# A change to a kernel

A Trainium2 kernel in Tile. Each change is traced through the code before it is run; then its result is given, and at the end why.

## The inputs

From the reference program:

~~~python
D_MODEL = 2048
BATCH = 1
SEQ = 256
DEPTH = 1
N_MIXERS = 2
HEAD_DIM = 128
GDN_QK_HEADS = D_MODEL // HEAD_DIM
GDN_V_HEADS = 2 * GDN_QK_HEADS
GDN_CONV = 4
GDN_CHUNK = 64
GDN_DQK = GDN_QK_HEADS * HEAD_DIM
GDN_DV = GDN_V_HEADS * HEAD_DIM
GDN_CONV_CH = 2 * GDN_DQK + GDN_DV
GDN_IN = GDN_CONV_CH + GDN_DV + 2 * GDN_V_HEADS
NSA_Q_HEADS = D_MODEL // HEAD_DIM
NSA_KV_HEADS = NSA_Q_HEADS // 4
NSA_GROUP = NSA_Q_HEADS // NSA_KV_HEADS
N_BRANCH = 3
CMP_LEN = 32
CMP_STRIDE = 16
SLC_LEN = 64
SLC_TOP = 16
WINDOW = 512
NSA_QBLOCK = 64
NSA_DQ = NSA_Q_HEADS * HEAD_DIM
NSA_DKV = NSA_KV_HEADS * HEAD_DIM
NSA_IN = NSA_DQ + 6 * NSA_DKV + NSA_Q_HEADS * N_BRANCH
_FF_RAW = -(-8 * D_MODEL // 3)
D_FF = -(-_FF_RAW // 256) * 256
ROPE_THETA = 10000.0
POS_OFFSET_MAX = 32768
LN_EPS = 1e-5
NORM_EPS = 1e-6
ALPHA_DN = (2 * DEPTH) ** 0.25
BETA_DN = (8 * DEPTH) ** -0.25
CHUNK = 64
CONV_WIDTH = D_MODEL
CONV_K = 3
SSM_WIDTH = D_MODEL // 2
SSM_GROUP = 16
SSM_STATE = 64
def setup_inputs(seed=0):
    out = dict(first_inputs(seed))
    for name, value in second_inputs(seed + 1).items():
        if name != "x":
            out[name + "_2"] = value
    return out
def setup_inputs(seed=0):
    import zlib
    import numpy as np
    out = dict(_drawn_inputs(seed))
    spreads = {}
    factors = {'mod_b': 4.884,
     'ln_b': 3.617,
     'gdn_norm_w': 3.353,
     'norm_g_2': 5.887,
     'a_re_2': 64.0,
     'a_im_2': 64.0,
     'log_dt_2': 64.0,
     'b_re_2': 64.0,
     'b_im_2': 64.0,
     'c_re_2': 64.0,
     'c_im_2': 64.0,
     'b_glu_2': 200.0,
     'final_g_2': 22.039,
     'd_skip_2': 4.817,
     'w_glu_2': 7.005,
     'w_out_b_2': 4.262}
    for name, (base, spread) in spreads.items():
        noise = np.random.default_rng([zlib.crc32(name.encode()), seed]).standard_normal(out[name].shape)
        drawn = base * np.exp(spread * noise) if base else spread * noise
        out[name] = __import__('jax').numpy.asarray(drawn.astype(out[name].dtype))
    for name, factor in factors.items():
        out[name] = (out[name] * factor).astype(out[name].dtype)
    return out
~~~

## The kernel

This version passes the check below. Parts that the changes do not touch are left out, as marked.

~~~python
import math
from contextlib import ExitStack
import numpy as np
import concourse.bass as bass
import concourse.tile as tile
from concourse import mybir
F32 = mybir.dt.float32
F32R = mybir.dt.float32r
I32 = mybir.dt.int32
AF = mybir.ActivationFunctionType
OP = mybir.AluOpType
T = 256
D = 2048
KD = D // 128
NQK = 16
NV = 32
NG = 8
HG = NV // NG
DFF = 5632
KF = DFF // 128
U = 4
ALPHA = 2.0 ** 0.25
LN_EPS = 1e-5
# ... lines 24 to 30 stand in the diff
    return [("z", 64 + HG * g + i) for i in range(HG)]
# ... lines 32 to 38 stand in the diff
KO = 14
OGB = 8
QKB = 8
BVB = 12
MAB = 4
FG = KF // 2
IN2 = {"v": 0, "bg": 16, "cg": 32, "za": 48, "u": 64, "zb": 72, "ga": 80, "gb": 96}
FFN_KO = [("gu", f + h * KF) for f in range(KO // 2) for h in range(2)]
TWO_KO = [IN2["u"] + i for i in range(8)] + [IN2[n] + f for f in range(2) for n in ("v", "cg", "bg", "za")][:6]
def plan():
    units = []
    def add(blocks):
        for i in range(0, len(blocks), U):
            units.append(blocks[i:i + U])
# ... lines 53 to 59 stand in the diff
    outer("gu", [ft for _, ft in FFN_KO])
    for g in range(2):
        f0 = KO // 2 if g == 0 else FG
        add([("gu", kt, f + h * KF) for f in range(f0, FG * (g + 1)) for h in range(2) for kt in range(KD)])
        add([("gd", kt, ft) for ft in range(KD) for kt in range(FG * g, FG * (g + 1))])
    outer("wi", TWO_KO)
    add([("wi", kt, IN2[n] + f) for f in range(1, 16) for n in ("v", "cg", "bg", "za")
         if IN2[n] + f not in TWO_KO for kt in range(KD)])
    add([b for f in range(8) for b in [("wg", kt, f) for kt in range(8)]
         + [("wi", kt, IN2["zb"] + f) for kt in range(KD)]])
    add([b for f in range(16) for b in [("wi", kt, IN2["ga"] + f) for kt in range(KD)]
         + [("wa", kt, f) for kt in range(16)] + [("wi", kt, IN2["gb"] + f) for kt in range(KD)]
         + [("wb", kt, f) for kt in range(8)]])
    add([("wo", kt, f) for f in range(16) for kt in range(16)])
    return units
def rsqrt(nc, pool, dst, src, n, name):
    i = pool.tile([128, 8], I32, tag="rsi", name=name + "i")[:, :n]
    h = pool.tile([128, 8], F32, tag="rsh", name=name + "h")[:, :n]
    t = pool.tile([128, 8], F32, tag="rst", name=name + "t")[:, :n]
    y = pool.tile([128, 8], F32, tag="rsy", name=name + "y")[:, :n]
    v = nc.vector
    v.tensor_scalar(i, src.bitcast(I32), 1, None, op0=OP.logical_shift_right)
    v.tensor_scalar(y.bitcast(I32), i, -1.0, 1597463007.0, op0=OP.mult, op1=OP.add)
    v.tensor_scalar(h, src, -0.5, None, op0=OP.mult)
    for k in range(3):
        v.tensor_tensor(t, y, y, op=OP.mult)
        v.tensor_tensor(t, t, h, op=OP.mult)
        v.scalar_tensor_tensor(dst if k == 2 else y, t, 1.5, y, op0=OP.add, op1=OP.mult)
# ... lines 88 to 96 left out
    X, N, P, I = view(x), view(n), view(p), view(i)
# ... lines 98 to 107 left out
    v.tensor_scalar(I, I, 23, None, op0=OP.logical_shift_left)
    v.scalar_tensor_tensor(dst, P, 1.0, I.bitcast(F32), op0=OP.add, op1=OP.mult)
# ... lines 110 to 112 left out
    def tile(self, shape, dtype, name=None):
        v = self.t[:shape[0], self.i, :int(np.prod(shape[1:]))]
        self.i += 1
        return v if dtype == F32 else v.bitcast(dtype)
class Timed:
    def __init__(self, eng, name, K):
        self.eng, self.name, self.K = eng, name, K
# ... lines 120 to 131 left out
    def __init__(self, gen, low, t, free=False):
        self.gen, self.low, self.ready, self.free = gen, low, t, free
class Kernel:
# ... lines 135 to 139 left out
        self.slots, self.slot_of, self.nslot = [0.0] * 5, {}, 0
# ... lines 141 to 144 left out
        self.wpool = pool(name="wpool", bufs=1)
        self.big = pool(name="big", bufs=1)
# ... lines 147 to 150 left out
        self.raw, self.hl = {}, {}
# ... lines 152 to 154 left out
        self.m_open = []
        self.nfront = 0
        self.alive = {}
    def load_to(self, n):
        n = min(n, len(self.units))
        while self.loaded < n:
            u = self.loaded
            nb = len(self.units[u])
            r = self.wpool.tile([128, U, 128], F32, tag="raw", name="raw", bufs=self.RAW)
            w = self.A["w"]
            src = bass.AP(tensor=w.tensor, offset=w.offset + int(self.off[u]),
# ... lines 166 to 169 left out
    def split_to(self, n):
        n = min(n, len(self.units))
        while self.split_done < n:
# ... lines 173 to 181 left out
            eng = self.nc.vector if vec <= max(now, self.t["gpsimd"]) + 0.12 + c * 0.0022 else self.nc.gpsimd
# ... lines 183 to 198 left out
    def mm3(self, ps, key, xh, xl, start, stop):
        h, l = self.block(key)
        t = self.nc.tensor
        t.matmul(ps, lhsT=h, rhs=xh, start=start, stop=False, skip_group_check=True)
        t.matmul(ps, lhsT=h, rhs=xl, start=False, stop=False, skip_group_check=True)
        t.matmul(ps, lhsT=l, rhs=xh, start=False, stop=stop, skip_group_check=True)
    def job(self, ps, name, ft, kts, xh, xl, clear=True):
        for i, kt in enumerate(kts):
            self.mm3(ps, (name, kt, ft), xh(kt), xl(kt), clear and i == 0, i == len(kts) - 1)
# ... lines 208 to 212 left out
        after = max([self.there.get(x, 0.0) for x in names[name == "tensor":]])
# ... lines 214 to 238 left out
    def add(self, gen, low=False, free=False):
        self.gens.append(Side(gen, low, self.t["tensor"], free))
    def front(self, gen):
        self.gens.insert(self.nfront, Side(gen, False, self.t["tensor"]))
        self.nfront += 1
# ... lines 244 to 275 left out
    def ahead(self, dst, src, eng=None):
# ... lines 277 to 280 left out
    def get(self, tag, n):
        while self.alive.get(tag, 0) >= n:
            yield None
        self.alive[tag] = self.alive.get(tag, 0) + 1
        rel = self.released.setdefault(tag, [0.0] * n)
        t = rel.pop(0)
        if self.cur and t > self.cur.ready:
            self.at(t)
            yield 1
    def put(self, tag, k=1):
        self.alive[tag] -= k
        self.released[tag] += [self.cur.ready if self.cur else self.t["tensor"]] * k
    def flag(self, key):
        self.flags[key] = self.cur.ready if self.cur else self.t["tensor"]
    def wait(self, *keys):
        while not all(k in self.flags for k in keys):
            yield None
        t = max([self.flags[k] for k in keys], default=0.0)
        if t > self.cur.ready:
            self.at(t)
            yield 1
    def need(self, *keys):
        self.idle(lambda: all(k in self.flags for k in keys), keys)
        self.t["tensor"] = max(self.t["tensor"], *[self.flags[k] for k in keys])
    def ps_m(self, shape=(128, 2, T), name="psm", readers=1):
        if len(self.m_open) >= 3:
            self.idle(lambda: self.m_open[0][0] <= 0, "ps_m")
            self.m_open.pop(0)
        self.m_open.append([readers])
        return self.psum.tile(list(shape), F32, tag="m", name=name, bufs=3)
    def ps_done(self, e):
        if e:
            e[0] -= 1
    def ps_s(self, shape=(128, 512), name="pss"):
        p = self.psum.tile(list(shape), F32, tag="s", name=name, bufs=5)
        self.slot_of = {n: i for n, i in self.slot_of.items() if i != self.nslot % 5}
        self.slot_of[p[:].tensor.name] = self.nslot % 5
        self.nslot += 1
        return p
# ... lines 320 to 322 left out
    def constants(self):
        nc, A, c = self.nc, self.A, self.const
        def get(name, shape, eng=None):
            t = c.tile(shape, F32, name="c_" + name)
            (eng or nc.scalar).dma_start(t[:], A[name])
            return t
        self.cvec = get("cvec", [128, KD])
        self.modb = get("modb", [128, 6, KD])
        self.ident = get("ident", [128, 128])
        self.mask = get("mask", [128, 128])
        nc.vector.tensor_scalar(self.mask[:], self.mask[:], 8192.0, -8192.0, op0=OP.mult, op1=OP.add)
        self.convw = get("convw", [128, 64, 4])
        self.small = get("small", [128, 1])
# ... lines 336 to 339 left out
        self.lng = get("lng", [128, 2, KD])
        self.lnb = get("lnb", [128, 2, KD])
        self.gains = get("gains", [128, 2, KD])
        self.convw2 = get("convw2", [128, 16, 3])
        self.s5d = get("s5d", [128, 8])
        self.bglu = get("bglu", [128, 8])
        nc.vector.tensor_scalar(self.bglu[:], self.bglu[:], 0.5, None, op0=OP.mult)
# ... lines 347 to 352 stand in the diff
        nc.scalar.activation(self.cond[:], self.cvec[:], AF.Silu)
        self.modv = c.tile([128, 6, KD], F32, name="modv")
        nc.vector.tensor_scalar(self.modb[:, 1], self.modb[:, 1], 1.0, None, op0=OP.add)
# ... lines 356 to 358 left out
    def modulate(self, sp):
# ... lines 360 to 362 left out
        def load(i):
            kt, q = divmod(i, 4)
            if kt < KD:
                m = sp.tile([128, 4, 256], F32, tag="mod", name="mod", bufs=9)
                mods[i] = m, self.ahead(m[:], self.A["moda"][kt, :, 4 * q:4 * q + 4])
                if q == 3:
                    xs[kt] = sp.tile([128, T], F32, tag="x", name="x", bufs=3)
# ... lines 370 to 373 left out
        for kt in range(KD):
# ... lines 375 to 392 left out
            x = xs.pop(kt)
            g.tensor_tensor(two[0][:], two[0][:], acc[1][:], op=OP.add)
            yield 1
            ps = self.ps_s((128, 2, 128))
            for s in range(2):
                for i, a in enumerate((acc[0], two[0])):
                    nc.tensor.matmul(ps[:, s], lhsT=a[:, 128 * s:128 * s + 128], rhs=self.ones[:],
                                     start=i == 0, stop=i == 1, skip_group_check=True)
            mv = self.modv
# ... lines 402 to 430 stand in the diff
        self.bv, self.E, self.cols = {}, {}, {}
        self.Mt, self.At, self.kg, self.TT, self.md = {}, {}, {}, {}, {}
        self.bgd = self.dram.tile([NV, T], F32, name="bgd")
        self.bgc = self.const.tile([128, 2, 64], F32, name="bgc")
        self.egl = self.const.tile([128, NV], F32, name="egl")
        self.egc1 = self.const.tile([128, NV], F32, name="egc1")
# ... lines 437 to 454 stand in the diff
        self.add(self.modulate(sp))
        for n, kts in enumerate(START_K):
            self.need(*[("h", kt) for kt in kts])
            if n == len(START_K) - 1:
                exp_exact(nc, sp, self.nal, self.nal, ([128, NV], lambda t: t[:]), "e2")
# ... lines 460 to 462 left out
                self.gp = gctx.enter_context(tc.tile_pool(name="gdn", bufs=1))
                self.add(self.gemv((2, 3, 4, 5)), low=True)
                for g in range(NG):
                    self.add(self.g_decay(g))
# ... lines 467 to 478 stand in the diff
            self.front(self.consumer(kind, ft, ps[:, 0], self.m_open[-1]))
    def hold(self, tag, n):
        for _ in self.get(tag, n):
            assert False, tag
    def consumer(self, kind, ft, ps, ent):
        if kind == "ba":
            return self.gates(ps, ent)
        if kind in "kq":
            return self.conv_qk(ps, ent, ft, kind, ft % 16)
        return self.conv_v(ps, ent, ft) if kind == "v" else self.z_gate(ps, ent, ft - 64)
    def conv_qk(self, ps, ent, ft, kind, i):
        if i not in self.qk:
            self.qk[i] = None
            yield from self.get("qk", QKB)
            self.qk[i] = self.qkp.tile([128, 2, T], F32, tag="qk", name="qk", bufs=QKB)
# ... lines 494 to 510 left out
    def conv_v(self, ps, ent, ft):
# ... lines 512 to 517 left out
        yield from self.wait("gates")
# ... lines 519 to 529 left out
    def z_gate(self, ps, ent, h):
        g, i = divmod(h, HG)
        if i == 0 and g not in self.og:
            yield from self.get("og", OGB)
            self.og[g] = self.ogp.tile([128, HG, T], F32, tag="og", name="og", bufs=OGB)
# ... lines 535 to 544 left out
        raw = scr[0:64, 28:32].rearrange("p a b -> p (a b)")
# ... lines 546 to 572 left out
        v.tensor_tensor(x, x, self.bcast(self.nal, 2, NV), op=OP.mult)
# ... lines 574 to 595 left out
    def g_decay(self, g):
        nc = self.nc
        yield from self.wait("rows", ("kq", g - 1) if g else "rows")
        E = self.gp.tile([128, HG, 2, 128], F32, tag="E", name="E")
        b = self.bgd
        src = bass.AP(tensor=b.tensor, offset=b[:].offset + HG * g * T, ap=[[0, 128], [1, HG * T]])
# ... lines 602 to 614 left out
    def g_kq(self, g):
# ... lines 616 to 618 left out
        yield from self.wait(*[(k, q0 + i) for k in "kq" for i in range(2)])
        yield from self.get("cols", 5)
        yield from self.get("sq", 1)
        sq = self.gp.tile([128, 2, 2, T], F32, tag="sq", name="sq")
# ... lines 623 to 636 left out
        yield from self.wait("gates")
        cl = self.gp.tile([128, 4, HG, 2], F32, tag="cl", name="cl", bufs=5)
        hs = slice(HG * g, HG * g + HG)
        for s in range(2):
            rk = r[:, s, 0, :, None].to_broadcast([128, 2, 2])
# ... lines 642 to 661 left out
        EB = self.gp.tile([128, HG, 2, 128], F32, tag="sq", name="EB")
# ... lines 663 to 665 left out
        yield from self.wait(("E", g))
# ... lines 667 to 671 left out
        for i in range(2):
            qk = self.qk[q0 + i]
# ... lines 674 to 703 left out
    def g_solve(self):
# ... lines 705 to 723 left out
        for g in range(NG):
# ... lines 725 to 729 left out
            yield from self.wait(("kq", g))
# ... lines 731 to 754 left out
    def relayout(self, g):
        yield from self.get("TT", 1)
        TT = self.gp.tile([128, 8, 64], F32, tag="TT", name="TT")
        for b in range(2):
            src = bass.AP(tensor=self.xd.tensor, offset=self.xd[:].offset + b * 4096,
# ... lines 760 to 764 left out
    def g_chain(self, g):
# ... lines 766 to 768 left out
        yield from self.wait(("solve", g), ("chain", g - 1) if g else ("solve", g), *[("v", h) for h in hs])
# ... lines 770 to 778 left out
        for s in range(2):
            rr = [self.bv[h][:, s] for h in hs]
# ... lines 781 to 832 left out
        sq = gp.tile([128, 2, HG, 128], F32, tag="sq", name="osq")
# ... lines 834 to 838 left out
        f = gp.tile([128, 2, HG], F32, tag="of", name="of")
# ... lines 840 to 853 left out
        yield from self.wait(*[("z", h) for h in hs])
        og = self.og[g]
# ... lines 856 to 866 left out
    def gemv(self, vecs, chunk=256, kb=2):
# ... lines 868 to 880 left out
        for i, (vec, c, k) in enumerate(jobs):
# ... lines 882 to 898 left out
            p = self.ps_s((128, n, 128))
            for j in range(n):
                nc.tensor.matmul(p[:, j], lhsT=acc[:, j * 128:(j + 1) * 128], rhs=self.ones[:],
                                 start=True, stop=True)
            w = slice(n * c, n * c + n)
            v.tensor_tensor(self.modv[:, vec, w], p[:, :, 0], self.modb[:, vec, w], op=OP.add)
            if c == D // chunk - 1:
                self.flag(("mod", vec))
    def gdn_out(self):
        nc = self.nc
# ... lines 909 to 926 stand in the diff
            nc.sync.dma_start(t[:], self.A["xt"][:, 4 * q:4 * q + 4])
            yield 1
            yield 1
            v.tensor_scalar(t[:], t[:], ALPHA, None, op0=OP.mult)
            self.flag(("x", q))
# ... lines 932 to 1019 stand in the diff
    def ffn(self):
# ... lines 1021 to 1037 stand in the diff
            ah = fp.tile([128, FG, T], F32R, name="ah")
            al = fp.tile([128, FG, T], F32R, name="al")
            def act(f, ps, ent):
                yield from self.get("sg", 3)
                sg = fp.tile([128, T], F32, tag="sg", name="sg", bufs=3)
# ... lines 1043 to 1045 left out
                yield 1
                nc.scalar.activation(ah[:, f % FG], sg[:], AF.Copy)
                v.tensor_tensor(al[:, f % FG], sg[:], ah[:, f % FG].bitcast(F32), op=OP.subtract)
# ... lines 1049 to 1059 stand in the diff
            for g in range(2):
# ... lines 1061 to 1076 stand in the diff
        v, g = nc.vector, nc.gpsimd
        sc = Scratch(self.ogp.tile([128, 4, T], F32, tag="og", name="ang", bufs=OGB), 0)
        col = lambda name: pool.tile([128, 32], F32, tag="s5" + name, name="s5" + name)
# ... lines 1080 to 1086 left out
        are, aim = prm[:, 0], prm[:, 1]
# ... lines 1088 to 1173 left out
    def s5_scan(self, pool):
# ... lines 1175 to 1181 left out
        for part in range(2):
            t = pool.tile([128, 4, T], F32, tag="tab", name="btf", bufs=4)
            tf = t[:].rearrange("p a b -> p (a b)")
            nc.sync.dma_start(tf, self.s5bt[part].rearrange("p f c -> p (f c)"))
            hf = bth[:, part].rearrange("p f c -> p (f c)")
# ... lines 1187 to 1189 left out
        self.tab, self.py = {}, {}
# ... lines 1191 to 1193 left out
                t = pool.tile([128, 4, T], F32, tag="tab", name="tab", bufs=4)
# ... lines 1195 to 1198 left out
        for f in range(8):
            yield from self.wait(("u", f), *([("y", f - 1)] if f > 1 else []))
            if f + 1 < 8:
                yield from self.wait(*([("y", f - 1)] if f else []))
                table(f + 1)
            for r in range(4):
                self.add(self.s5_tile(pool, f, r))
                yield from self.wait(("s5", 4 * f + r - 1) if f or r else ("u", f))
    def s5_tile(self, pool, f, r):
# ... lines 1208 to 1213 left out
        for part in range(2):
            h, l = self.bth[rows, part, f], self.btl[rows, part, f]
            for i, (w, x) in enumerate(((h, self.uh), (h, self.ul), (l, self.uh))):
                nc.tensor.matmul(p[:, part], lhsT=w, rhs=x[rows, f], start=i == 0 and part == 0, stop=i == 2,
                                 skip_group_check=True)
# ... lines 1219 to 1247 left out
        u = self.uf[:, f]
# ... lines 1249 to 1251 left out
        nc.scalar.activation(t1, u, AF.Square)
        v.tensor_scalar(t1, t1, 0.044715, 1.0, op0=OP.mult, op1=OP.add)
        tt(v, t1, t1, u, OP.mult)
        nc.scalar.activation(t2, t1, AF.Tanh, scale=math.sqrt(2 / math.pi))
        v.scalar_tensor_tensor(u, t2, 1.0, u, op0=OP.add, op1=OP.mult)
        self.put("sx")
        self.flag(("y", f))
        yield 1
# ... lines 1260 to 1297 stand in the diff
            nc.scalar.activation(p[:], ps[:, 0], AF.Copy)
            v.tensor_tensor(p[:], p[:], ps[:, 1], op=OP.mult)
            ent[0] = 0
            yield 1
            acc = self.ya[f // 4][:, f % 4]
            nc.scalar.activation(acc, p[:], AF.Copy, scale=self.convw2[:, f, 2:3])
# ... lines 1304 to 1306 left out
            self.put("pc")
            self.flag(("cv", f))
            yield 1
        def conv_gate(f, ps, ent):
            yield from self.wait(("cv", f))
            yield from self.get("sz", 2)
            sz = sp.tile([128, T], F32, tag="sz", name="sz", bufs=2)
# ... lines 1314 to 1318 left out
            nc.gpsimd.tensor_tensor(acc, acc, sz[:], op=OP.mult)
            self.put("sz")
            self.flag(("ya", f))
# ... lines 1322 to 1335 stand in the diff
                    continue
                ps = self.ps_m()
                for h in range(2):
                    self.job(ps[:, h], "wi", IN2[names[h]] + f, range(KD), hk, lk)
                self.front((conv_in if w == 0 else conv_gate)(f, ps, self.m_open[-1]))
        self.need(*[("y", f) for f in range(8)])
        ybh = sp.tile([128, 8, T], F32R, tag="bth", name="ybh")
        ybl = sp.tile([128, 8, T], F32R, tag="btl", name="ybl")
        for q in range(2):
            w = slice(4 * q, 4 * q + 4)
            nc.scalar.activation(ybh[:, w], self.uf[:, w], AF.Copy, scale=0.5)
            v.scalar_tensor_tensor(ybl[:, w], self.uf[:, w], 0.5, ybh[:, w].bitcast(F32),
                                   op0=OP.mult, op1=OP.subtract)
        y2h = tp.tile([128, 8, T], F32R, tag="uh", name="y2h")
        y2l = tp.tile([128, 8, T], F32R, tag="ul", name="y2l")
        def glu(f, ps, ent):
            t = sp.tile([128, 2, T], F32, tag="glu", name="glu", bufs=2)
# ... lines 1353 to 1371 left out
        with tc.tile_pool(name="last", bufs=1) as lp:
# ... lines 1373 to 1381 left out
            def gated(f, w, ps, ent):
# ... lines 1383 to 1393 left out
                nc.scalar.activation(mh[:, f], t[:], AF.Copy, scale=0.5)
                v.scalar_tensor_tensor(ml[:, f], t[:], 0.5, mh[:, f].bitcast(F32), op0=OP.mult, op1=OP.subtract)
                self.put("gt", 2)
                self.flag(("m", f))
                yield 1
            for f in range(16):
                ps = self.ps_m()
                self.job(ps[:, 0], "wi", IN2["ga"] + f, range(KD), hk, lk)
                self.job(ps[:, 1], "wa", f, range(16), lambda k: yah[:, k], lambda k: yal[:, k])
                self.front(gated(f, 0, ps, self.m_open[-1]))
                ps = self.ps_m()
                self.job(ps[:, 0], "wi", IN2["gb"] + f, range(KD), hk, lk)
                self.job(ps[:, 1], "wb", f, range(8), lambda k: y2h[:, k], lambda k: y2l[:, k])
# ... lines 1407 to 1430 stand in the diff
    with ExitStack() as ctx:
        ctx.enter_context(tc.manual_schedule())
        K = Kernel(ctx, tc, A, stop, dbg)
        K.gvp = ctx.enter_context(tc.tile_pool(name="gvp", bufs=1))
        K.cpool = ctx.enter_context(tc.tile_pool(name="cpool", bufs=2))
        K.ogp = ctx.enter_context(tc.tile_pool(name="ogp", bufs=1))
        K.constants()
        K.gdn()
        if stop == "gdn":
            K.drain()
            for g in range(NG):
# ... lines 1442 to 1456 left out
def blocks_of(inp):
    src = {n: np.asarray(inp[k])[0] for n, k in
# ... lines 1459 to 1466 left out
        for i, (name, kt, ft) in enumerate(u):
# ... lines 1468 to 1527 left out
~~~

## The check

Each version is built for the chip and then run in the instruction-level simulator with its race detector on. The run must end, and the outputs must be finite and agree with the reference within bounds. A version can fail by a data race, a semaphore race, a deadlock, NaN or inf, wrong values, a read of memory that it has not written, or a refusal by the build. The simulator fills memory that was never written with NaN and refuses most reads of bytes that still belong to an earlier tile. Tile gives a tile its slot at its first write; tiles of one tag take their slots in the order in which the code first writes them, while other ready work may be reordered; a deadlock over slots is found when the kernel is built. The race detector takes semaphore waits and drains, with what follows from them, as order. Queue order serves between TensorE's matmuls and transposes, except in the row-tile case below; on another engine it does not order a compute instruction's write after an earlier compute instruction's read, whatever the distance. It also counts as data races, when nothing orders them, two engines on one PSUM bank and 32-partition quadrant, reads included; two matmuls from different row tiles of one tiling mode into one bank and quadrant; and two Pool instructions in which different Q7 cores both read or both write the same 16 partitions, the cores being counted from each operand's start partition. A wait on an engine's compute instruction covers its earlier compute instructions. Most reads of SBUF or PSUM bytes last written under another tensor's name are refused, padding included.

## Change 1, to the kernel above

~~~diff
--- before.py
+++ after.py
@@ -24,7 +24,7 @@
 NORM_EPS = 1e-6
 MAGIC = 12582912.0
 def kq_tiles(g):
-    return [("k", 16 + 2 * g + i) for i in range(2)] + [("q", 2 * g + i) for i in range(2)]
+    return [t for i in range(2) for t in (("k", 16 + 2 * g + i), ("q", 2 * g + i))]
 def v_tiles(g):
     return [("v", 32 + HG * g + i) for i in range(HG)]
 def z_tiles(g):
@@ -32,7 +32,8 @@
 LEAD = 3
 ZLEAD = 7
 START_K = ((0, 1), (2, 3), (4, 5, 6, 7), (8, 9, 10, 11), (12, 13, 14, 15))
-START = [("ba", 96)] + [t for g in range(LEAD) for t in kq_tiles(g)] + [t for g in range(ZLEAD) for t in z_tiles(g)]
+START = [t for g in range(LEAD) for t in kq_tiles(g)] + [t for g in range(ZLEAD) for t in z_tiles(g)]
+START = [[("ba", 96)]] + [START[i:i + 2] for i in range(0, len(START), 2)]
 REST = []
 for _g in range(NG):
     REST += (kq_tiles(_g) if _g >= LEAD else []) + v_tiles(_g) + (z_tiles(_g) if _g >= ZLEAD else [])
@@ -53,7 +54,7 @@
     def outer(name, fts):
         for kt in range(KD):
             add([(name, kt, ft) for ft in fts])
-    add([("gi", kt, ft) for kts in START_K for _, ft in START for kt in kts])
+    add([("gi", kt, ft) for kts in START_K for tiles in START for _, ft in tiles for kt in kts])
     add([("gi", kt, ft) for _, ft in REST for kt in range(KD)])
     for a in (0, 16):
         add([("go", kt, ft) for ft in range(KD) for kt in range(a, a + 16)])
@@ -347,6 +348,7 @@
         self.s5r = c.tile([128, 32], F32, name="s5r")
         self.s5tab = self.dram.tile([8, 2, 128, 4, T], F32, name="s5tab")
         self.s5bt = self.dram.tile([2, 128, 8, 128], F32, name="s5bt")
+        self.sums = c.tile([128, 4], F32, name="sums")
         self.ones = c.tile([128, 128], F32, name="ones")
         nc.vector.memset(self.ones[:], 1.0)
         self.cond = c.tile([128, KD], F32, name="cond")
@@ -402,29 +404,26 @@
             for s in (1, 0):
                 v.tensor_tensor(mv[:, s, kt:kt + 1], ps[:, 1 - s, 0:1], self.modb[:, s, kt:kt + 1], op=OP.add)
             sc, sh = mv[:, 1, kt:kt + 1], mv[:, 0, kt:kt + 1]
-            nc.scalar.activation(self.hh[:, kt], x[:], AF.Identity, bias=sh, scale=sc)
+            nc.scalar.activation(self.hk(kt), x[:], AF.Identity, bias=sh, scale=sc)
             hf = sp.tile([128, T], F32, tag="hf", name="hf", bufs=2)
             v.tensor_scalar(hf[:], x[:], sc, sh, op0=OP.mult, op1=OP.add)
-            v.tensor_tensor(self.hl_[:, kt], hf[:], self.hh[:, kt].bitcast(F32), op=OP.subtract)
+            v.tensor_tensor(self.lk(kt), hf[:], self.hk(kt).bitcast(F32), op=OP.subtract)
             self.flag(("h", kt))
             yield 1
-    def gather(self, i, ps, ent, first, last):
-        kind, ft = START[i]
-        dst = self.place[i]
+    def gather(self, tiles, dst, ps, ent, first, last):
         if first:
             self.nc.scalar.activation(dst, ps, AF.Copy)
         else:
             self.nc.vector.tensor_tensor(dst, ps, dst, op=OP.add)
         self.ps_done(ent)
         if last:
-            yield 1
-            yield from self.consumer(kind, ft, dst, None)
+            for i, (kind, ft) in enumerate(tiles):
+                self.front(self.consumer(kind, ft, dst[:, i], None))
+            yield 1
     def gdn(self):
         nc, tc = self.nc, self.tc
-        self.hh = self.big.tile([128, KD, T], F32R, tag="acth", name="hh")
-        self.hl_ = self.big.tile([128, KD, T], F32R, tag="actl", name="hl")
-        hk = lambda k: self.hh[:, k]
-        lk = lambda k: self.hl_[:, k]
+        self.acts("x")
+        hk, lk = self.hk, self.lk
         gctx = self.gctx = ExitStack()
         self.qkp = gctx.enter_context(tc.tile_pool(name="qkp", bufs=1))
         self.og, self.qk, self.place = {}, {}, []
@@ -437,18 +436,18 @@
         for g in list(range(ZLEAD)) + [NG - 1]:
             self.hold("og", OGB)
             self.og[g] = self.ogp.tile([128, HG, T], F32, tag="og", name="og", bufs=OGB)
-        for kind, ft in START:
+        for tiles in START:
+            kind, ft = tiles[0]
             if kind == "ba":
-                self.place.append(self.og[NG - 1][:, 0])
+                self.place.append(self.og[NG - 1][:, 0:1])
             elif kind == "z":
                 g, i = divmod(ft - 64, HG)
-                self.place.append(self.og[g][:, i])
+                self.place.append(self.og[g][:, i:i + 2])
             else:
                 i = ft % 16
-                if i not in self.qk:
-                    self.hold("qk", QKB)
-                    self.qk[i] = self.qkp.tile([128, 2, T], F32, tag="qk", name="qk", bufs=QKB)
-                self.place.append(self.qk[i][:, 0 if kind == "k" else 1])
+                self.hold("qk", QKB)
+                self.qk[i] = self.qkp.tile([128, 2, T], F32, tag="qk", name="qk", bufs=QKB)
+                self.place.append(self.qk[i][:])
         start = tc.tile_pool(name="start", bufs=1)
         sp = start.__enter__()
         self.load_to(2)
@@ -467,12 +466,12 @@
                     self.add(self.g_kq(g))
                     self.add(self.g_chain(g))
                 self.add(self.g_solve(), free=True)
-            for i, (kind, ft) in enumerate(START):
-                if i % 2 == 0:
-                    ps = self.ps_m(readers=min(2, len(START) - i))
-                ent = self.m_open[-1]
-                self.job(ps[:, i % 2], "gi", ft, kts, hk, lk, i % 2 == 0)
-                self.front(self.gather(i, ps[:, i % 2], ent, n == 0, n == len(START_K) - 1))
+            for tiles, dst in zip(START, self.place):
+                ps = self.ps_m()
+                for i, (kind, ft) in enumerate(tiles):
+                    self.job(ps[:, i], "gi", ft, kts, hk, lk, i == 0)
+                self.front(self.gather(tiles, dst, ps[:, :len(tiles)], self.m_open[-1], n == 0,
+                                       n == len(START_K) - 1))
         for kind, ft in REST:
             ps = self.ps_m()
             self.job(ps[:, 0], "gi", ft, range(KD), hk, lk)
@@ -909,18 +908,19 @@
         v = nc.vector
         self.r = [None] * 4
         self.need(("mod", 2))
-        def split(g, h, l, k):
-            nc.scalar.activation(h[:, k:k + 4], self.og[g][:], AF.Copy)
-            v.tensor_tensor(l[:, k:k + 4], self.og[g][:], h[:, k:k + 4].bitcast(F32), op=OP.subtract)
+        def split(g, h, l):
+            nc.scalar.activation(h[:], self.og[g][:], AF.Copy)
+            v.tensor_tensor(l[:], self.og[g][:], h[:].bitcast(F32), op=OP.subtract)
             self.put("og")
             del self.og[g]
-        def evict(f, ps, ent):
-            r = self.r[f // 4]
-            v.scalar_tensor_tensor(r[:, f % 4], ps, self.modv[:, 2, f:f + 1], r[:, f % 4],
-                                   op0=OP.mult, op1=OP.add)
+        def evict(half, f, ps, ent):
+            r = self.rk(f)
+            v.scalar_tensor_tensor(r, ps, self.modv[:, 2, f:f + 1], r, op0=OP.mult, op1=OP.add)
             self.ps_done(ent)
-            self.flag(("r", f))
-            yield 1
+            self.flag(("r", half, f))
+            yield 1
+            if half:
+                yield from self.centred(pp, 0, f)
         def fetch(q):
             yield from self.get("og", OGB)
             t = self.r[q] = self.ogp.tile([128, 4, T], F32, tag="og", name="r", bufs=OGB)
@@ -932,88 +932,120 @@
             yield 1
         for half in range(2):
             if half == 0:
-                h = self.big.tile([128, KD, T], F32R, tag="acth", name="oh")
-                l = self.big.tile([128, KD, T], F32R, tag="actl", name="ol")
+                self.acts("o")
+                h, l = self.hq, self.lq
             else:
                 self.need(("chain", NG - 1))
                 self.gctx.close()
                 post = self.tc.tile_pool(name="post", bufs=1)
                 pp = post.__enter__()
-                h = pp.tile([128, KD, T], F32R, name="oh2")
-                l = pp.tile([128, KD, T], F32R, name="ol2")
+                h = [pp.tile([128, 4, T], F32R, name="oh2") for _ in range(4)]
+                l = [pp.tile([128, 4, T], F32R, name="ol2") for _ in range(4)]
+                self.front(self.centre(pp, 0, [("r", 1, f) for f in range(8)]))
             for g in range(4):
                 self.need(("chain", 4 * half + g))
-                split(4 * half + g, h, l, 4 * g)
+                split(4 * half + g, h[g], l[g])
             if half == 0:
                 for q in range(4):
                     self.add(fetch(q))
             for f in range(KD):
                 ps = self.ps_m()
                 self.job(ps[:, 0], "go", f, range(16 * half, 16 * half + 16),
-                         lambda k: h[:, k % 16], lambda k: l[:, k % 16])
+                         lambda k: h[k % 16 // 4][:, k % 4], lambda k: l[k % 16 // 4][:, k % 4])
                 if half == 0:
                     self.need(("x", f // 4))
-                self.front(evict(f, ps[:, 0], self.m_open[-1]))
+                self.front(evict(half, f, ps[:, 0], self.m_open[-1]))
         self.need(("mod", 3), ("mod", 4))
         self.drain()
         post.__exit__(None, None, None)
     def bcast(self, t, n, width):
         return t[:, None, :].to_broadcast([128, n, width])
-    def norm_cols(self, pool, sq, eps, scale):
+    def acts(self, name):
+        self.hq, self.lq = [[self.big.tile([128, 4, T], F32R, tag="act%s%d" % (p, q), name=name + p)
+                             for q in range(4)] for p in "hl"]
+    def hk(self, k):
+        return self.hq[k // 4][:, k % 4]
+    def lk(self, k):
+        return self.lq[k // 4][:, k % 4]
+    def rk(self, k):
+        return self.r[k // 4][:, k % 4]
+    def centre(self, pool, which, keys):
+        yield from self.wait(*keys)
         nc = self.nc
-        p = self.ps_s((128, 2))
-        for q in range(4):
-            s4 = sq(q)
-            for i in range(4):
-                for s in range(2):
-                    nc.tensor.matmul(p[:, s:s + 1], lhsT=s4[:, i, s * 128:(s + 1) * 128],
-                                     rhs=self.ones[:, 0:1], start=q == 0 and i == 0 and s == 0,
-                                     stop=q == 3 and i == 3, skip_group_check=True)
-        c = pool.tile([128, 2], F32, tag="ncol", name="ncol")
-        r = pool.tile([128, 2], F32, tag="nrs", name="nrs")
-        nc.vector.tensor_scalar(c[:], p[:], 1.0 / D, eps, op0=OP.mult, op1=OP.add)
-        rsqrt(nc, self.cpool, r[:], c[:], 2, "rn")
-        b = self.ps_s((128, 2, 128))
-        for s in range(2):
-            nc.tensor.transpose(b[:, s], r[:, s:s + 1].to_broadcast([128, 128]), self.ident[:])
+        nc.vector.memset(self.sums[:], 0.0)
+        p = self.ps_s((128, T))
+        for k in range(8):
+            nc.tensor.matmul(p[:], lhsT=self.ones[:], rhs=self.rk(k), start=k == 0, stop=k == 7)
+        self.mid = pool.tile([128, T], F32, tag="mid", name="mid")
+        nc.scalar.activation(self.mid[:], p[:], AF.Copy, scale=2.0 / D)
+        self.flag(("mid", which))
+        yield 1
+        for q, eng in enumerate((nc.vector, nc.gpsimd)):
+            eng.tensor_tensor(self.r[q][:], self.r[q][:], self.bcast(self.mid, 4, T), op=OP.subtract)
+        yield 1
+        for k in range(8):
+            yield from self.tile_sums(pool, which, k)
+    def centred(self, pool, which, k):
+        if k < 8:
+            return
+        yield from self.wait(("mid", which))
+        self.nc.vector.tensor_tensor(self.rk(k), self.rk(k), self.mid[:], op=OP.subtract)
+        yield from self.tile_sums(pool, which, k)
+    def tile_sums(self, pool, which, k, mean=True):
+        nc = self.nc
+        yield from self.get("sqt", 2)
+        sq = pool.tile([128, T], F32, tag="sqt", name="sqt", bufs=2)
+        nc.scalar.activation(sq[:], self.rk(k), AF.Square)
+        yield 1
+        p = self.ps_s((128, 4))
+        for i in range(0 if mean else 2, 4):
+            src = (self.rk(k), sq[:])[i // 2]
+            nc.tensor.matmul(p[:, i:i + 1], lhsT=src[:, i % 2 * 128:i % 2 * 128 + 128], rhs=self.ones[:, 0:1],
+                             start=i == (0 if mean else 2), stop=i == 3, skip_group_check=True)
+        self.put("sqt")
+        w = slice(0 if mean else 2, 4)
+        nc.vector.tensor_tensor(self.sums[:, w], self.sums[:, w], p[:, w], op=OP.add)
+        self.flag(("sum", which, k))
+        yield 1
+    def scales(self, which, eps, dst=None):
+        nc = self.nc
+        v = nc.vector
+        n = 4 if which < 2 else 2
+        if which < 3:
+            self.need(*[("sum", which, k) for k in range(KD)])
+        c = self.cpool.tile([128, 4], F32, tag="ncol", name="ncol")
+        r = self.cpool.tile([128, 4], F32, tag="nrs", name="nrs")
+        v.tensor_scalar(c[:, 2:4], self.sums[:, 2:4], 1.0 / D, eps, op0=OP.mult, op1=OP.add)
+        if n == 4:
+            v.tensor_scalar(c[:, 0:2], self.sums[:, 0:2], 1.0 / D, None, op0=OP.mult)
+            v.tensor_tensor(r[:, 2:4], c[:, 0:2], c[:, 0:2], op=OP.mult)
+            v.tensor_tensor(c[:, 2:4], c[:, 2:4], r[:, 2:4], op=OP.subtract)
+        rsqrt(nc, self.cpool, r[:, 0:2], c[:, 2:4], 2, "rn")
+        if n == 4:
+            v.tensor_tensor(r[:, 2:4], c[:, 0:2], r[:, 0:2], op=OP.mult)
+        b = self.ps_s((128, 2, T)) if dst is None else dst
+        for i in range(n):
+            nc.tensor.transpose(b[:, i // 2, i % 2 * 128:i % 2 * 128 + 128],
+                                r[:, i:i + 1].to_broadcast([128, 128]), self.ident[:])
         return b
-    def center(self, pool):
-        nc = self.nc
-        p = self.ps_s((128, T))
-        for k in range(KD):
-            nc.tensor.matmul(p[:], lhsT=self.ones[:], rhs=self.r[k // 4][:, k % 4],
-                             start=k == 0, stop=k == KD - 1)
-        mu = pool.tile([128, T], F32, tag="mu", name="mu")
-        nc.scalar.activation(mu[:], p[:], AF.Copy, scale=1.0 / D)
-        for q in range(4):
-            eng = nc.gpsimd if q == 3 else nc.vector
-            eng.tensor_tensor(self.r[q][:], self.r[q][:], self.bcast(mu, 4, T), op=OP.subtract)
-    def squares(self, pool, bufs=2):
-        def sq(q):
-            s4 = pool.tile([128, 4, T], F32, tag="sq4", name="sq4", bufs=bufs)
-            self.nc.scalar.activation(s4[:], self.r[q][:], AF.Square)
-            return s4
-        return sq
-    def layer_norm(self, pool, which):
-        nc = self.nc
-        self.center(pool)
-        b = self.norm_cols(pool, self.squares(pool), LN_EPS, None)
-        b = b[:].rearrange("p s t -> p (s t)")
-        for q in range(4):
-            nc.vector.tensor_tensor(self.r[q][:], self.r[q][:], self.bcast(b, 4, T), op=OP.mult)
-    def affine(self, k, which):
-        r = self.r[k // 4][:, k % 4]
-        self.nc.vector.tensor_scalar(r, r, self.lng[:, which, k:k + 1], self.lnb[:, which, k:k + 1],
-                                     op0=OP.mult, op1=OP.add)
-    def outer(self, name, fts, prep):
+    def normalize(self, k, which, b):
+        r = self.rk(k)
+        self.nc.vector.tensor_tensor(r, r, b[:, 0], op=OP.mult)
+        self.nc.vector.tensor_tensor(r, r, b[:, 1], op=OP.subtract)
+        self.nc.scalar.activation(r, r, AF.Identity, scale=self.lng[:, which, k:k + 1],
+                                  bias=self.lnb[:, which, k:k + 1])
+    def outer(self, name, fts, prep, hooks={}):
         ko = [self.ps_m(readers=2) for _ in range(3)] + [self.ps_s((128, 2, T)) for _ in range(4)]
         prep(0)
         prep(1)
         for kt in range(KD):
-            if kt + 2 < KD:
-                prep(kt + 2)
+            for k in (2 * kt + 2, 2 * kt + 3):
+                if k < KD:
+                    prep(k)
+            if kt in hooks:
+                hooks[kt]()
             for i in range(KO):
-                self.mm3(ko[i // 2][:, i % 2], (name, kt, fts[i]), self.hh[:, kt], self.hl_[:, kt],
+                self.mm3(ko[i // 2][:, i % 2], (name, kt, fts[i]), self.hk(kt), self.lk(kt),
                          kt == 0 and i % 2 == 0, kt == KD - 1)
         ent = self.m_open[-3:] + [[2] for _ in range(4)]
         return list(zip(ko, ent))
@@ -1021,17 +1053,16 @@
         nc, tc = self.nc, self.tc
         v = nc.vector
         with tc.tile_pool(name="ffn", bufs=1) as fp:
-            self.hh = self.big.tile([128, KD, T], F32R, tag="acth", name="h2h")
-            self.hl_ = self.big.tile([128, KD, T], F32R, tag="actl", name="h2l")
-            self.layer_norm(fp, 0)
+            self.acts("f")
+            planes = self.scales(0, LN_EPS)
             def prep(k):
-                self.affine(k, 0)
-                r = self.r[k // 4][:, k % 4]
+                self.normalize(k, 0, planes)
+                r = self.rk(k)
                 s, b = self.modv[:, 4, k:k + 1], self.modv[:, 3, k:k + 1]
-                nc.scalar.activation(self.hh[:, k], r, AF.Identity, bias=b, scale=s)
+                nc.scalar.activation(self.hk(k), r, AF.Identity, bias=b, scale=s)
                 hf = fp.tile([128, T], F32, tag="hf", name="hf", bufs=2)
                 v.tensor_scalar(hf[:], r, s, b, op0=OP.mult, op1=OP.add)
-                v.tensor_tensor(self.hl_[:, k], hf[:], self.hh[:, k].bitcast(F32), op=OP.subtract)
+                v.tensor_tensor(self.lk(k), hf[:], self.hk(k).bitcast(F32), op=OP.subtract)
             first = self.outer("gu", [ft for _, ft in FFN_KO], prep)
             for q in range(4):
                 v.tensor_scalar(self.r[q][:], self.r[q][:], ALPHA, None, op0=OP.mult)
@@ -1049,11 +1080,14 @@
                 self.put("sg")
                 self.flag(("act", f))
                 yield 1
-            def down(f, ps, ent):
-                r = self.r[f // 4][:, f % 4]
+            def down(half, f, ps, ent):
+                r = self.rk(f)
                 v.scalar_tensor_tensor(r, ps, self.modv[:, 5, f:f + 1], r, op0=OP.mult, op1=OP.add)
                 self.ps_done(ent)
+                self.flag(("d", half, f))
                 yield 1
+                if half:
+                    yield from self.centred(fp, 1, f)
             for f, (ps, ent) in enumerate(first):
                 self.front(act(f, ps, ent))
             self.add(self.s5_setup(fp))
@@ -1061,16 +1095,17 @@
                 for f in range(KO // 2 if g == 0 else FG, FG * (g + 1)):
                     ps = self.ps_m()
                     for h in range(2):
-                        self.job(ps[:, h], "gu", f + h * KF, range(KD), lambda k: self.hh[:, k],
-                                 lambda k: self.hl_[:, k])
+                        self.job(ps[:, h], "gu", f + h * KF, range(KD), self.hk, self.lk)
                     self.front(act(f, ps, self.m_open[-1]))
                 self.need(*[("act", f) for f in range(FG * g, FG * (g + 1))])
                 self.need(("mod", 5))
+                if g:
+                    self.front(self.centre(fp, 1, [("d", 1, f) for f in range(8)]))
                 for f in range(KD):
                     ps = self.ps_m()
                     self.job(ps[:, 0], "gd", f, range(FG * g, FG * (g + 1)), lambda k: ah[:, k - FG * g],
                              lambda k: al[:, k - FG * g])
-                    self.front(down(f, ps[:, 0], self.m_open[-1]))
+                    self.front(down(g, f, ps[:, 0], self.m_open[-1]))
             self.drain()
     def s5_setup(self, pool):
         nc = self.nc
@@ -1260,38 +1295,72 @@
     def second(self, out):
         nc, tc = self.nc, self.tc
         v = nc.vector
-        self.hh = self.big.tile([128, KD, T], F32R, tag="acth", name="h3h")
-        self.hl_ = self.big.tile([128, KD, T], F32R, tag="actl", name="h3l")
+        self.acts("s")
         tp_ = tc.tile_pool(name="two", bufs=1)
         tp = tp_.__enter__()
-        with tc.tile_pool(name="norm2", bufs=1) as npool:
-            self.layer_norm(npool, 1)
-            for k in range(KD):
-                self.affine(k, 1)
-            b = self.norm_cols(npool, self.squares(npool), NORM_EPS, None)
-            rr = npool.tile([128, T], F32, name="rr")
-            nc.scalar.activation(rr[:], b[:].rearrange("p s t -> p (s t)"), AF.Copy)
-            def prep(k):
-                t = npool.tile([128, T], F32, tag="hf", name="hf", bufs=3)
-                v.tensor_tensor(t[:], self.r[k // 4][:, k % 4], rr[:], op=OP.mult)
-                s = self.gains[:, 0, k:k + 1]
-                nc.scalar.activation(self.hh[:, k], t[:], AF.Copy, scale=s)
-                v.scalar_tensor_tensor(self.hl_[:, k], t[:], s, self.hh[:, k].bitcast(F32),
-                                       op0=OP.mult, op1=OP.subtract)
-            first = self.outer("wi", TWO_KO, prep)
         self.uh = tp.tile([128, 8, T], F32R, tag="uh", name="uh")
         self.ul = tp.tile([128, 8, T], F32R, tag="ul", name="ul")
         sp_ = tc.tile_pool(name="s5", bufs=1)
         sp = sp_.__enter__()
         self.uf = sp.tile([128, 8, T], F32, name="uf")
+        rr = tp.tile([128, T], F32, name="rr")
+        planes = self.scales(1, LN_EPS)
+        def operand(k, t):
+            s = self.gains[:, 0, k:k + 1]
+            nc.scalar.activation(self.hk(k), t, AF.Copy, scale=s)
+            v.scalar_tensor_tensor(self.lk(k), t, s, self.hk(k).bitcast(F32), op0=OP.mult, op1=OP.subtract)
+        def prep(k):
+            self.normalize(k, 1, planes)
+            operand(k, self.rk(k))
+        hold = {}
+        def square(q):
+            def run():
+                if q == 0:
+                    hold["p"] = self.ps_s((128, 2, T))
+                p = hold["p"]
+                s4 = sp.tile([128, 4, T], F32, tag="tab", name="sq4", bufs=4)
+                nc.scalar.activation(s4[:], self.r[q][:], AF.Square)
+                for i in range(4):
+                    for s in range(2):
+                        nc.tensor.matmul(p[:, 0, s:s + 1], lhsT=s4[:, i, s * 128:(s + 1) * 128],
+                                         rhs=self.ones[:, 0:1], start=q == 0 and i == 0 and s == 0,
+                                         stop=q == 3 and i == 3, skip_group_check=True)
+            return run
+        def factors():
+            p = hold["p"]
+            v.tensor_copy(self.sums[:, 2:4], p[:, 0, 0:2])
+            self.scales(3, NORM_EPS, p[:])
+            nc.scalar.activation(rr[:], p[:, 0], AF.Copy)
+        def rebuild(q):
+            def run():
+                for k in range(4 * q, 4 * q + 4):
+                    t = sp.tile([128, T], F32, tag="cp", name="hf", bufs=2)
+                    v.tensor_tensor(t[:], self.rk(k), rr[:], op=OP.mult)
+                    operand(k, t[:])
+            return run
+        hooks = {8 + q: square(q) for q in range(4)}
+        hooks[12] = factors
+        hooks.update({13 + q: rebuild(q) for q in range(3)})
+        first = self.outer("wi", TWO_KO, prep, hooks)
+        rebuild(3)()
         self.ya = [self.ogp.tile([128, 4, T], F32, tag="og", name="ya", bufs=OGB) for _ in range(4)]
         def take_u(f, ps, ent):
-            nc.scalar.activation(self.uh[:, f], ps, AF.Copy)
-            v.tensor_copy(self.uf[:, f], ps)
-            self.ps_done(ent)
-            v.tensor_tensor(self.ul[:, f], self.uf[:, f], self.uh[:, f].bitcast(F32), op=OP.subtract)
+            w = slice(f, f + 2)
+            v.tensor_tensor(self.uf[:, w], ps, self.bcast(rr, 2, T), op=OP.mult)
+            ent[0] = 0
+            nc.scalar.activation(self.uh[:, w], self.uf[:, w], AF.Copy)
+            v.tensor_tensor(self.ul[:, w], self.uf[:, w], self.uh[:, w].bitcast(F32), op=OP.subtract)
             self.flag(("u", f))
-            yield 1
+            self.flag(("u", f + 1))
+            yield 1
+        def scaled(gen, f, ps, ent):
+            yield from self.get("scl", 2)
+            t = sp.tile([128, 2, T], F32, tag="glu", name="scl", bufs=2)
+            v.tensor_tensor(t[:], ps, self.bcast(rr, 2, T), op=OP.mult)
+            ent[0] = 0
+            yield 1
+            yield from gen(f, t, [0])
+            self.put("scl")
         def conv_in(f, ps, ent):
             yield from self.get("pc", 2)
             p = sp.tile([128, T], F32, tag="cp", name="cp", bufs=2)
@@ -1322,14 +1391,12 @@
             yield 1
         for i, (ps, ent) in enumerate(first):
             if i < 4:
-                for h in range(2):
-                    self.front(take_u(2 * i + h, ps[:, h], ent))
+                self.front(take_u(2 * i, ps[:], ent))
             else:
                 f, w = divmod(i - 4, 2)
-                self.front((conv_in if w == 0 else conv_gate)(f, ps, ent))
+                self.front(scaled(conv_in if w == 0 else conv_gate, f, ps[:], ent))
         self.add(self.s5_scan(sp))
-        hk = lambda k: self.hh[:, k]
-        lk = lambda k: self.hl_[:, k]
+        hk, lk = self.hk, self.lk
         for f in range(1, 16):
             for w, names in enumerate((("v", "cg"), ("bg", "za"))):
                 if IN2[names[0]] + f in TWO_KO:
@@ -1407,24 +1474,29 @@
                 self.front(gated(f, 1, ps, self.m_open[-1]))
             self.need(*[("m", f) for f in range(16)])
             self.drain()
+            v.memset(self.sums[:], 0.0)
             def last(f, ps, ent):
-                r = self.r[f // 4][:, f % 4]
+                r = self.rk(f)
                 v.tensor_tensor(r, ps, r, op=OP.add)
                 self.ps_done(ent)
-                yield 1
+                yield from self.tile_sums(lp, 2, f, mean=False)
+                nc.scalar.activation(r, r, AF.Copy, scale=self.gains[:, 1, f:f + 1])
             for f in range(16):
                 ps = self.ps_m()
                 self.job(ps[:, 0], "wo", f, range(16), lambda k: mh[:, k], lambda k: ml[:, k])
                 self.front(last(f, ps[:, 0], self.m_open[-1]))
             self.drain()
-            b = self.norm_cols(lp, self.squares(lp, 1), NORM_EPS, None)
-            b = b[:].rearrange("p s t -> p (s t)")
+            b = self.scales(2, NORM_EPS)
+            rr = lp.tile([128, T], F32, name="rl")
+            nc.scalar.activation(rr[:], b[:, 0], AF.Copy)
             for q in range(4):
                 r = self.r[q]
-                v.tensor_tensor(r[:], r[:], self.bcast(b, 4, T), op=OP.mult)
-                for i in range(4):
-                    nc.scalar.activation(r[:, i], r[:, i], AF.Copy, scale=self.gains[:, 1, 4 * q + i:4 * q + i + 1])
-                nc.sync.dma_start(out[:, 4 * q:4 * q + 4], r[:])
+                if q == 1:
+                    nc.gpsimd.tensor_tensor(r[:], r[:], self.bcast(rr, 4, T), op=OP.mult)
+                else:
+                    v.tensor_tensor(r[:], r[:], self.bcast(b[:, 0], 4, T), op=OP.mult)
+            for q in (0, 2, 1, 3):
+                nc.sync.dma_start(out[:, 4 * q:4 * q + 4], self.r[q][:])
         tp_.__exit__(None, None, None)
 def emit(tc, A, out, stop=None, dbg=None):
     nc = tc.nc
~~~

### Trace

1. Hunks, in order.
- `kq_tiles` now gives k,q,k,q. `START` becomes one single and 20 pairs; `plan` walks the pairs.
- `constants` adds `self.sums` [128,4] in the const pool.
- `modulate` writes `self.hk(kt)` and `self.lk(kt)`.
- `gather` evicts a whole pair, then fronts the consumers.
- `gdn` uses `acts("x")`, with eight tags `acth0..3` and `actl0..3`.
- `gdn_out`: `split` works on whole quarter tiles. Half 1 builds lists of four `oh2` and four `ol2`. `evict` feeds `centred`.
- New helpers: `centre`, `centred`, `tile_sums`, `scales`, `normalize`. `outer` gets double prep and hooks.
- `ffn` uses `scales(0)`, and `down` feeds `centred`.
- `second`: unscaled operands with late `rr`, hooks at kt 8..15, tags `tab`, `cp` and `glu` reused.
- The tail uses per-tile sums and a Pool multiply.

2. START: the first trip is `[("ba", 96)]`, one job into `ps[:, 0]`, evicted as `ps[:, :1]` into `og[7][:, 0:1]`. The second is k16 and q0 into `qk[0][:]`, [128,2,T]. The last is z 26 and 27 of group 6, `og[6][:, 2:4]`. `kq_tiles` for g=0..2 gives i=0..5, six holds against QKB 8. Weight order is kts, pair, ft, kt in `plan` and the same in the loop. One `ps_m` has one reader and one `ps_done`; counts agree.

3. Does the second job of a pair lose its first matmul? `clear` is `i == 0`, so job 1 has start=False. The bank's bits were cleared by job 0's first matmul over the 2 KiB bank, so columns 256..511 are overwritten and then accumulated. That closes it. `front` inside a side changes `gens` while sides run; the stepping loop is left out, so nothing is concluded.

4. `acts`: [128,4,T] in F32R is 4096 bytes, and four of them equal the old 16384 per plane. The explicit tags `"act%s%d" % (p, q)` differ by q, so the four quarters live in four slots. `acts("o")` follows every `gi` job in program order, so earlier tiles' releases depend only on earlier instructions.

5. Half 1: `h = [pp.tile([128, 4, T], F32R, name="oh2") for _ in range(4)]`, with `pp` from `tile_pool(name="post", bufs=1)`. No `tag=` and no `bufs=`. Which slot does each get? Tiles of one tag share `bufs` slots, and the default tag comes from the tile's name, so loop tiles share. An explicit name takes the place of the inferred variable: `constants` makes its tiles through one variable `t` in `get`, named `"c_" + name`, and all stay alive. All four tiles here are named `oh2`, so they have one tag and one slot of 4096 bytes. `ol2` is the same.

6. Running the loop for half 1. g=0: `nc.scalar.activation(h[:], ...)` writes h[0], which takes the slot; `l[0]` takes the other. g=1: the activation writes h[1], whose first write needs the slot of h[0]. h[0] is released after all its accessors. Those include every `job(..., "go", f, range(16, 32), ...)`, where `h[k % 16 // 4]` reads h[0] for k=16..19 at each f=0..15. At f=0, k=20 reads h[1], and at f=1, k=16 reads h[0] again. TensorE matmuls go in program order here, under `tc.manual_schedule()`, so the last h[0] read, at f=15, lies behind the h[1] read at f=0. That read needs the h[1] write, and the write needs the release of h[0]. The cycle is closed, whichever order the sides take.

7. Could anything free h[0] sooner? `split` puts back only the `og` tag. The self-made counters `get`/`put` do not name `oh2`. The old single [128,KD,T] tile needed just one slot. Nothing printed breaks the cycle. The remaining doubt is whether the builder makes tags distinct for explicit names; the printed passing code gives `tag=` on every repeated tile that can be seen, so it does not test that.

8. `centre`: the mean of k 0..7 is `scale=2.0 / D` = 1/1024 over 1024 rows. The `memset` of sums precedes the `mid` flag, and `centred` for k≥8 waits on `("mid", which)`. Sums columns 0:2 and 2:4 are therefore written before `scales` reads them. `scales` forms E[x²]−mean², and the planes hold rs and mean·rs. `normalize` computes x·rs − mean·rs, then gain and bias. One PSUM input per Vector instruction, and Pool touches only `r[1]` and `mid` in SBUF, so operands are legal.

9. PSUM in `outer`: planes (1) plus four `s` tiles makes 5 of 5, and `m` has 3; eight banks. `hold["p"]` at kt=8 is a sixth `s` tile. The prep of k=15 comes at kt=6 (2·6+3), so planes has its last reader before kt=8. Whether a leftover gemv chunk asks for an `s` bank meanwhile depends on `drain`, which is left out.

10. Hooks in `second`: square(0..3) at kt 8..11 reads `r` finished by kt=6. `factors` at 12 copies `p[:, 0, 0:2]` before the transposes overwrite it. `rebuild(0)` at 13 rewrites operands 0..3, read at kt 0..3. `rebuild(2)` at 15 rewrites 8..11. `rebuild(3)` follows all matmuls. The 14 outputs are scaled by `rr` in `take_u` and `scaled`. `scl` permits 2 of tag `glu` with bufs=2, and conv_in(0) finishes without needing the third holder.

11. Tail: `memset` of sums precedes `tile_sums(..., mean=False)`, which uses columns 2:4 with start at i=2. `rl` is written by ScalarE before Pool reads it. The gain is applied after the square was taken, and the DMAs follow the multiplies.

12. Weighing: the numerics, bank counts and hooks hold on the printed lines. The four live `oh2` tiles in one slot would stop on every schedule, and the slot cycle would be met when the kernel is built, before any run. The forecast is a deadlock, with the default-tag rule for explicit names as the only reserve.

Verdict before the run: it deadlocks (chance of passing: 20 in 100).

### Result

The version deadlocked.

~~~text
DeadlockException: Deadlock detected!
Tile raw_14365 (needed by I-14366, InstDMACopy from kernel.py::124) is waiting for a slot of tag 'raw' (without tag= or offset=, a tile's tag is its name) of pool 'wpool' (bufs=6); all of that tag's slots are held by raw_13908, raw_13926, raw_13944, raw_14311, raw_14329, raw_14347.
Tile oh2_14295 (needed by I-14304, InstActivation from kernel.py::124) is waiting for a slot of tag 'oh2' (without tag= or offset=, a tile's tag is its name) of pool 'post' (bufs=1); all of that tag's slots are held by oh2_14294.
If the tiles on a line above must be live at the same time, raise bufs= for their tag or give some of them another tag.
  line 1595, in kernel: with tile.TileContext(nc) as tc:
~~~

## Trying a fix

Steps 5 to 7 found this fault: `oh2_14295`, the second quarter, waits for the only slot of tag `oh2` in pool `post` (bufs=1), held by `oh2_14294`. The line about `raw_14365` shows the weight loads stopped too. The repair must give both lists four slots; `ol2` has the same slip.

~~~diff
--- before.py
+++ after.py
@@ -940,6 +940,6 @@
                 post = self.tc.tile_pool(name="post", bufs=1)
                 pp = post.__enter__()
-                h = [pp.tile([128, 4, T], F32R, name="oh2") for _ in range(4)]
-                l = [pp.tile([128, 4, T], F32R, name="ol2") for _ in range(4)]
+                h = [pp.tile([128, 4, T], F32R, name="oh2", bufs=4) for _ in range(4)]
+                l = [pp.tile([128, 4, T], F32R, name="ol2", bufs=4) for _ in range(4)]
                 self.front(self.centre(pp, 0, [("r", 1, f) for f in range(8)]))
             for g in range(4):
~~~

Each quarter now has its own slot, so no first write waits for matmuls that come after it. The two tags take 4 times 4096 bytes each, 32768 together, as the two old whole planes did; `mid` and `sqt` add 3072 bytes to `post`. What remains is a fault that the deadlock hid: the order of `tile_sums` against its neighbours, or the `s` slots in `outer`, both of which rest partly on left-out lines. Passing is somewhat more likely than not. Chance of passing: 64 in 100.

The patched version passed the check.

The run confirms that `bufs=4` on both lists cures the fault; the patched version was not run on a chip. It adds no order and gives up nothing of the change: the quarters stay separate, in the bytes that the two whole planes took. The message names `oh2` alone, so no run tested the `ol2` line by itself; the code shows the same reads there through `l[k % 16 // 4]`. The forecast's worry over `tile_sums` and the `s` slots rested partly on left-out lines and did not come true.

## Why change 1 failed

The rule that decides the case stands in the message: "without tag= or offset=, a tile's tag is its name". A list of tiles with one name therefore has only the slots that `bufs` gives that tag, and a tile that is still to be read cannot give its slot up. Before the change, one `oh2` tile and one `ol2` tile of [128, KD, T] each needed a single slot, so `bufs=1` was enough. The `raw` line is likely a consequence of the blocked activation `I-14304` on ScalarE.

On a chip. The build stops while the instructions are being ordered, so no program exists and nothing reaches a chip.

The trace in hindsight. Steps 5 and 6 decided it, and they hold. The doubt in step 7, "whether the builder makes tags distinct for explicit names", is settled: the name is the tag. The trace did not foresee the `raw` wait, which the message adds. Step 3, on `front` inside a side, and step 9, on `drain`, left doubts that rested on left-out lines. Both lie outside what the message names; the patched version, which keeps those lines, passed the check.

To carry over. When one tile is split into a list of tiles made in a loop, check that each one live at the same time has its own `tag=` or name, or that `bufs=` covers them all, since without `tag=` or `offset=` the name is the tag.
